# A change to a kernel

A Trainium2 kernel in raw Bass. Each change is traced through the code before it is run; then its result is given, and at the end why.

## The inputs

From the reference program:

~~~python
D_MODEL = 1024
BATCH = 1
SEQ = 256
DEPTH = 1
CHUNK = 128
N_SGU_GROUPS = 8
SGU_WIDTH = D_MODEL
SGU_GROUP_DIM = SGU_WIDTH // N_SGU_GROUPS
N_HEADS = 8
HEAD_DIM = 128
ATTN_WIDTH = N_HEADS * HEAD_DIM
Q_BLOCK = 128
D_FF = -(-8 * D_MODEL // (3 * 256)) * 256
EPS = 1e-6
_IN_SIZES = (SGU_WIDTH, SGU_WIDTH, ATTN_WIDTH, ATTN_WIDTH, ATTN_WIDTH, D_MODEL, D_MODEL, N_HEADS)
IN_WIDTH = sum(_IN_SIZES)
IN_SPLITS = tuple(int(s) for s in np.cumsum(_IN_SIZES)[:-1])
GRID_W = 64
N_MEM = 256
HEAD_DIM_2 = 64
MIX_WIDTH = D_MODEL
POOL_WIDTH = MIX_WIDTH // 4
POOL_WINDOWS = (2, 4, 8, 16)
POOL_GROUP = POOL_WIDTH // len(POOL_WINDOWS)
MLSTM_WIDTH = MIX_WIDTH // 4
MLSTM_HEADS = MLSTM_WIDTH // HEAD_DIM_2
MLSTM_CHUNK = 128
MLSTM_CONV = 5
ATTN_Q_WIDTH = MIX_WIDTH // 2
ATTN_Q_HEADS = ATTN_Q_WIDTH // HEAD_DIM_2
ATTN_KV_HEADS = ATTN_Q_HEADS // 4
ATTN_KV_WIDTH = ATTN_KV_HEADS * HEAD_DIM_2
ROPE_THETA = 10000.0
IN_COLS = sum(IN_SPLITS_2)
CA_HEADS = 4
N_EXPERTS = 16
def setup_inputs(seed=0):
    out = dict(first_inputs(seed))
    for name, value in second_inputs(seed + 1).items():
        if name != "x":
            out[name + "_2"] = value
    return out
def setup_inputs(seed=0):
    import zlib
    import numpy as np
    out = dict(_drawn_inputs(seed))
    spreads = {}
    factors = {'norm_mix_g_2': 2.904,
     'pool_scale_2': 4.181,
     'mlstm_norm_g_2': 6.765,
     'q_norm_g_2': 8.0,
     'k_norm_g_2': 8.0,
     'norm_mem_g_2': 8.0,
     'norm_ffn_g_2': 3.372}
    for name, (base, spread) in spreads.items():
        noise = np.random.default_rng([zlib.crc32(name.encode()), seed]).standard_normal(out[name].shape)
        drawn = base * np.exp(spread * noise) if base else spread * noise
        out[name] = jnp.asarray(drawn.astype(out[name].dtype))
    for name, factor in factors.items():
        out[name] = (out[name] * factor).astype(out[name].dtype)
    return out
~~~

## The kernel

This version passes the check below. Parts that the changes do not touch are left out, as marked.

~~~python
from contextlib import ExitStack
import concourse.bass as bass
from concourse import mybir
F32 = mybir.dt.float32
F32R = mybir.dt.float32r
U8 = mybir.dt.uint8
U32 = mybir.dt.uint32
ACT = mybir.ActivationFunctionType
ALU = mybir.AluOpType
AX = mybir.AxisListType
P = 128
T = 256
D = 1024
KD = 8
UNIT = 2048
NSPLIT = 4
NRAW = 3
NCON = 1072
EPS = 1e-6
NEG = -1e30
class Line:
    def __init__(self, sem):
        self.sem = sem
        self.ops = []
    def do(self, fn, after):
        self.ops.append((fn, [t for t in after if t is not None]))
        return self, len(self.ops) - 1
class Load:
    def __init__(self, sem, value):
        self.sem = sem
        self.value = value
# ... lines 32 to 34 left out
        for _, after in line.ops:
# ... lines 36 to 45 left out
        def run(eng):
            seen = {}
            for i, (fn, after) in enumerate(line.ops):
                for t in after:
                    sem, value = (t.sem, t.value) if isinstance(t, Load) else (t[0].sem, counts[id(t[0]), t[1]])
                    if seen.get(id(sem), 0) < value:
                        eng.wait_ge(sem, value)
                        seen[id(sem)] = value
                ins = fn(eng)
                if (id(line), i) in wanted:
                    ins.then_inc(line.sem, 1)
# ... lines 57 to 59 left out
def program(nc, io, out):
    ctx = ExitStack()
    with ctx:
        build(nc, ctx, io, out)
def build(nc, ctx, io, out):
    def place(name, shape, dt, at):
        with ExitStack() as below:
            if at:
                below.enter_context(nc.sbuf_tensor(name + "_at", [P, at], U8))
            return below.enter_context(nc.sbuf_tensor(name, shape, dt))
    def sem(name):
        return ctx.enter_context(nc.semaphore(name))
    pe, act_l, dve, pool, sp = lines = [Line(sem("s_" + n)) for n in ("pe", "act", "dve", "pool", "sp")]
    def mm(out_, lhsT, rhs, start, stop, *after):
        return pe.do(lambda e: e.matmul(out_, lhsT, rhs, start=start, stop=stop), after)
    def tr(out_, in_, *after):
        return pe.do(lambda e: e.transpose(out_, in_, ident[:, :]), after)
    def act(out_, in_, func, *after, **kw):
        return act_l.do(lambda e: e.activation(out_, in_, func, **kw), after)
    def tt(out_, a, b, op, *after):
        return dve.do(lambda e: e.tensor_tensor(out_, a, b, op), after)
    def ts(out_, a, s1, s2, op0, op1, *after):
        if op1 is None:
            return dve.do(lambda e: e.tensor_scalar(out_, a, s1, None, op0=op0), after)
        return dve.do(lambda e: e.tensor_scalar(out_, a, s1, s2, op0=op0, op1=op1), after)
    def stt(out_, a, s, b, op0, op1, *after):
        return dve.do(lambda e: e.scalar_tensor_tensor(out=out_, in0=a, scalar=s, in1=b, op0=op0, op1=op1), after)
    def ttr(out_, a, b, scale, init, op0, op1, acc, *after):
        return dve.do(lambda e: e.tensor_tensor_reduce(out_, a, b, scale, init, op0, op1, acc), after)
    def copy(out_, a, *after):
        return dve.do(lambda e: e.tensor_copy(out_, a), after)
    def scan2(out_, a, b, op0, op1, *after):
        return dve.do(lambda e: e.tensor_tensor_scan(out_, a, b, 0.0, op0, op1), after)
    def reduce(out_, a, op, *after):
        return dve.do(lambda e: e.tensor_reduce(out_, a, AX.X, op), after)
    def scan(out_, a, op, *after):
        return dve.do(lambda e: e.tensor_tensor_scan(out_, a, a, 0.0, op, op), after)
    def power(out_, a, *after):
        n = a.shape[1]
        return pool.do(lambda e: e.tensor_tensor(out_, a, MH[:, 0:n], ALU.pow), [mh, *after])
    def fill(tile, value, *after):
        return pool.do(lambda e: e.memset(tile, value), after)
    def top8(value, place_, table, more, *after):
        m = dve.do(lambda e: e.max(value, table), after)
        i = dve.do(lambda e: e.max_index(place_, value, table), [m])
        return m, i, dve.do(lambda e: e.match_replace(table, value, table, -1.0), [i]) if more else None
    def recip(out_, a, *after):
        return dve.do(lambda e: e.reciprocal(out_, a), after)
    def load(line, dst, src, s, value, *after):
        line.do(lambda e: e.dma_start(dst, src).then_inc(s, 16), after)
        return Load(s, value)
    def at(kb):
        return int(kb * 1024)
    X = place("X", [P, 2, D], F32, 0)
    CON = place("CON", [P, NCON], F32, at(8))
    SM = place("SM", [P, 256], F32, at(14.5))
    SMALL = at(15.5)
    BF = place("BF", [P, 1], F32, SMALL)
    GBC = place("GBC", [P, 1], F32, SMALL + 16)
    SGC = place("SGC", [P, 8], F32, SMALL + 320)
    MH = place("MH", [P, 16], F32, SMALL + 352)
    XTH = place("XTH", [P, KD, T], F32R, at(16))
    XTL = place("XTL", [P, KD, T], F32R, at(24))
    RAW = [place(f"RAW{i}", [P, UNIT], F32, at(32 + 8 * i)) for i in range(NRAW)]
    SPH = [place(f"SPH{i}", [P, UNIT], F32R, at(56 + 16 * i)) for i in range(NSPLIT)]
    SPL = [place(f"SPL{i}", [P, UNIT], F32R, at(64 + 16 * i)) for i in range(NSPLIT)]
    XN = place("XN", [P, 2, D], F32, at(120))
    G = [place(f"G{i}", [P, D], F32, at(128 + 4 * i)) for i in range(2)]
    QT = place("QT", [P, 8, T], F32, at(136))
    KT = place("KT", [P, 8, T], F32, at(144))
    VA = place("VA", [P, 2, D], F32, at(152))
    MTH = place("MTH", [P, 8, T], F32R, at(144))
    MTL = place("MTL", [P, 8, T], F32R, at(152))
    TGB = place("TGB", [P, 8, T], F32, at(160))
    TGA = place("TGA", [P, 8, T], F32, at(168))
    WT = place("WT", [P, 8, P], F32, at(176))
    BSP = place("BSP", [P, 8, P], F32, at(180))
    AH = [place(f"AH{i}", [P, T], F32R, at(184 + i)) for i in range(2)]
    SN = [place(f"SN{i}", [P, 384], F32, at(187 + 1.5 * i)) for i in range(2)]
    PR = [place(f"PR{i}", [P, 384], F32, at(190 + 1.5 * i)) for i in range(2)]
    PT = [place(f"PT{i}", [P, 384], F32, at(193 + 1.5 * i)) for i in range(2)]
    TMP = [place(f"TMP{i}", [P, T], F32, at(196 + i)) for i in range(3)]
    HTH = place("HTH", [P, 8, T], F32R, at(144))
    HTL = place("HTL", [P, 8, T], F32R, at(152))
    MEMH = place("MEMH", [P, KD, T], F32R, at(160))
    MEML = place("MEML", [P, KD, T], F32R, at(168))
    FT = [place(f"FT{i}", [P, T], F32, at(176 + i)) for i in range(4)]
    MEM = place("MEM", [P, 2, D], F32, at(186))
    JUNK = place("JUNK", [P, D], F32, at(203))
    CK = place("CK", [P, 4, T], F32, at(199))
    CV = place("CV", [P, 2, 512], F32, at(203))
    RW = place("RW", [P, KD, 16], F32, at(207))
    AG = place("AG", [P, 2, 4, T], F32, at(120))
    QKG = place("QKG", [P, 640], F32, at(128))
    NG = place("NG", [P, T], F32, at(130.5))
    GS = at(131.5)
    CW = place("CW", [P, 4, 5], F32, GS)
    PSC = place("PSC", [P, 2], F32, GS + 80)
    UP = place("UP", [P, 2, T], F32, at(132))
    DT = place("DT", [P, 2, T], F32, at(134))
    CI = place("CI", [P, 4, 260], F32, at(136))
    CO = place("CO", [P, 4, T], F32, at(140.25))
    QK = place("QK", [P, 4, T], F32, at(144.25))
    MV = place("MV", [P, 2, 4, 65], F32, at(148.25))
    MO = place("MO", [P, 2, T], F32, at(150.5))
    AQK = place("AQK", [P, 2, 640], F32, at(152.5))
    AV = place("AV", [P, 2, P], F32, at(157.5))
    CTH = place("CTH", [P, 8, T], F32R, at(16))
    CTL = place("CTL", [P, 8, T], F32R, at(24))
    RT = place("RT", [P, 640], F32, at(176.5))
    QKT = place("QKT", [P, 5, T], F32, at(179))
    EX = [place(f"EX{i}", [P, 384], F32, at(184 + 1.5 * i)) for i in range(3)]
    GWR = place("GWR", [P, D], F32, at(180))
    GWH = place("GWH", [P, D], F32R, at(184))
    GWL = place("GWL", [P, D], F32R, at(188))
    HN = place("HN", [P, 4, 64], F32, at(190))
    HS = place("HS", [P, 2, T], F32, at(191))
    PWB = place("PWB", [P, 2, P], F32, at(193))
    LG = [place(f"LG{i}", [P, T], F32, at(176.5 + i)) for i in range(2)]
    MT2 = place("MT2", [P, T], F32, at(194))
    BC = place("BC", [P, T], F32, at(195))
    MS = place("MS", [P, T], F32, at(196))
    NAC = place("NAC", [P, 2, P], F32, at(197))
    SP_ = [place(f"SP{i}", [P, 512], F32, at(136 + 2 * i)) for i in range(4)]
    ST_ = [place(f"ST{i}", [P, 512], F32, at(120 + 2 * i)) for i in range(4)]
    CQ = place("CQ", [P, 4, T], F32, at(144.25))
    OTH = place("OTH", [P, 4, T], F32R, at(24))
    OTL = place("OTL", [P, 4, T], F32R, at(28))
    WFR = place("WFR", [P, D], F32, at(132))
    WFH = place("WFH", [P, D], F32R, at(160))
    WFL = place("WFL", [P, D], F32R, at(164))
    CL = place("CL", [P, T], F32R, at(199))
    CR = place("CR", [P, T], F32R, at(200))
    PIOTA = place("PIOTA", [P, 2], F32, SMALL + 416)
    HT = place("HT", [P, KD, T], F32, at(16))
    XS = place("XS", [P, KD, 512], F32, at(16))
    HH = place("HH", [P, 2, D], F32R, at(32))
    HL = place("HL", [P, 2, D], F32R, at(40))
    SEL = place("SEL", [P, 2, 512], F32R, at(48))
    IOTA = place("IOTA", [P, T], F32, at(52))
    AFT = place("AFT", [16, T], F32, at(53))
    IDXU = place("IDXU", [16, 32], U32, at(54))
    IDXF = place("IDXF", [16, 32], F32, at(54) + 128)
    GATE = place("GATE", [16, 32], F32, at(54) + 256)
    AFF = place("AFF", [P, 2, 16], F32, at(54) + 384)
    COLS = place("COLS", [P, 2, 16], F32, at(54) + 512)
    GF = place("GF", [P, D], F32, at(32))
    YT = place("YT", [P, D], F32, at(36))
    BD = place("BD", [16, 16, 32], F32, at(199))
    REP = place("REP", [16, 2, 4, 32], F32, at(201))
    SG = place("SG", [P, 512], F32, at(199))
    HHT = place("HHT", [P, 4, P], F32, at(201))
    YS = place("YS", [P, 512], F32, at(203))
    GT = [place(f"GT{i}", [P, T], F32, at(205 + i)) for i in range(2)]
    RING = [place(f"RING{i}", [P, 4096], F32, at(55 + 16 * i)) for i in range(9)]
    PB = [ctx.enter_context(nc.psum_tensor(f"PB{i}", [P, 512], F32)) for i in range(8)]
    held = [[] for _ in range(8)]
    ident = CON[:, 0:128]
    MK = CON[:, 128:384]
    MKC = CON[:, 256:384]
    MKF = CON[:, 384:640]
    ROPE = CON[:, 640:896].rearrange("p (w t c) -> p w t c", w=2, t=2)
    ONE = CON[:, 896:1024]
    NEGI = CON[:, 1024:1064]
    HM = CON[:, 1064:1072]
    cols = iter(range(256))
    def small(n=1):
        c = [next(cols) for _ in range(n)]
        return SM[:, c[0]:c[0] + n]
# ... lines 229 to 233 left out
    def gain(i, name, *after):
        gains[i] += 16
        return load(act_l, G[i][:, :], io[name].rearrange("(a n) -> a n", a=1).to_broadcast([P, D]), s_g[i], gains[i], *after)
    def once(dst, src):
        load(act_l, dst, src, s_c, 0)
    def column(name):
        return io[name].rearrange("(n a) -> n a", a=1)
# ... lines 241 to 244 left out
    NU = io["wst"].shape[0]
    state = {"piece": 0, "loads": 0}
    raw_in = []
    raw_free = {}
    unit_free = {}
    parts = {}
    def stream_load():
        u = state["loads"]
        if u < NU:
            state["loads"] += 1
            raw_in.append(load(sp, RAW[u % NRAW][:, :], io["wst"][u], s_w[u % NRAW], 16 * (u // NRAW + 1),
                               *raw_free.get(u - NRAW, ())))
    stream_load()
    x_in.append(load(sp, X[:, 1, :], io["x"][P:T, :], s_x[1], 16))
    for _ in range(NRAW - 1):
        stream_load()
    def split_piece():
        u, q = divmod(state["piece"], 4)
        if u >= NU or (u >= NSPLIT and u - NSPLIT not in unit_free):
            return False
        state["piece"] += 1
        c = slice(512 * q, 512 * (q + 1))
        src = RAW[u % NRAW][:, c]
        hi = SPH[u % NSPLIT][:, c]
        lo = SPL[u % NSPLIT][:, c]
        free = unit_free.get(u - NSPLIT)
        h = act(hi, src, ACT.Copy, raw_in[u], free)
        l = tt(lo, src, hi.bitcast(F32), ALU.subtract, h, free)
        parts.setdefault(u, []).append(l)
        if q == 3:
            raw_free[u] = (h, l)
            stream_load()
        return True
    def bg(n):
        for _ in range(n):
            if not split_piece():
                return
    def unit(u):
        while len(parts.get(u, ())) < 4:
            assert split_piece(), u
        return SPH[u % NSPLIT], SPL[u % NSPLIT], parts[u]
    def mm3(out_, lh, ll, rh, rl, first, last, *after):
        mm(out_, ll, rh, first, False, *after)
        mm(out_, lh, rl, False, False)
        return mm(out_, lh, rh, False, last)
    def wblock(u, s, bank, ah, al, ready, ahead=2):
        hi, lo, got = unit(u)
        hv = hi[:, :].rearrange("p (k c) -> p k c", k=KD)
        lv = lo[:, :].rearrange("p (k c) -> p k c", k=KD)
        for k in range(KD):
            after = [got[k // 2], *ready] + (held[bank] if k == 0 else [])
            t = mm3(PB[bank][:, 0:T], hv[:, k, s * P:(s + 1) * P], lv[:, k, s * P:(s + 1) * P],
                    ah[:, k, :], al[:, k, :], k == 0, k == KD - 1, *after)
        if s == 1:
            unit_free[u] = t
        bg(ahead)
        return t
    def rpart(u, nk, k0, c0, bank, ah, al, tile, first, last, ready, width=512):
        hi, lo, got = unit(u)
        cw = UNIT // nk
        hv = hi[:, :].rearrange("p (k c) -> p k c", k=nk)
        lv = lo[:, :].rearrange("p (k c) -> p k c", k=nk)
        for k in range(nk):
            x = slice(tile * P, (tile + 1) * P)
            after = [got[(k * cw + c0) // 512], *ready] + (held[bank] if first and k == 0 else [])
            t = mm3(PB[bank][:, 0:width], ah[:, k0 + k, x], al[:, k0 + k, x],
                    hv[:, k, c0:c0 + width], lv[:, k, c0:c0 + width], first and k == 0, last and k == nk - 1, *after)
        return t
    def rchunk(u, banks, ah, al, ready):
        ts_ = []
        for t in range(2):
            for i in range(2):
                tok = rpart(u + i, 4, 4 * i, 0, banks[t], ah, al, t, i == 0, i == 1, ready[2 * t:2 * t + 2])
                if t == 1:
                    unit_free[u + i] = tok
                bg(2)
            ts_.append(tok)
        return ts_
    def rtile(uu, bank_, tile, ready):
        for i in range(2):
            tok = rpart(uu + i, 4, 4 * i, 0, bank_, XTH, XTL, tile, i == 0, i == 1, ready)
            if tile == 1:
                unit_free[uu + i] = tok
            bg(2)
        return tok
    def rsqrt(ms, *after):
        r = small()
        return r, power(r, ms, *after)
    def prenorm(t, g, ready, free=()):
        m = [small(), small()]
        hs = [slice(512 * i, 512 * i + 512) for i in range(2)]
        a = [act(XN[:, t, hs[i]], X[:, t, hs[i]], ACT.Square, ready[i], *free, scale=1.0 / 32, accum_out=m[i]) for i in range(2)]
        d = stt(m[0], m[0], EPS, m[1], ALU.add, ALU.add, *a)
        r, p = rsqrt(m[0], d)
        return [stt(XN[:, t, hs[i]], X[:, t, hs[i]], r, G[g[0]][:, hs[i]], ALU.mult, ALU.mult, p, g[1], ready[i]) for i in range(2)]
    def turn(src, t, ready, banks):
        res = []
        for j in range(2):
            b = banks[j]
            for i in range(4):
                k = 4 * j + i
                w = tr(PB[b][:, i * P:(i + 1) * P], src[:, t, k * P:(k + 1) * P], ready[j], id_in, *held[b])
            res.append(w)
        return res
    def split_turned(t, turned, banks, hi, lo, free):
        res = []
        x = slice(t * P, (t + 1) * P)
        for j in range(2):
            ps = PB[banks[j]][:, :].rearrange("p (k c) -> p k c", k=4)
            h = act(hi[:, 4 * j:4 * j + 4, x], ps, ACT.Copy, turned[j], *free)
            l = tt(lo[:, 4 * j:4 * j + 4, x], ps, hi[:, 4 * j:4 * j + 4, x].bitcast(F32), ALU.subtract, h, *free)
            held[banks[j]] = [h, l]
            res.append(l)
        return res
    junk = [None, None]
    def postnorm(t, yb, g, ready):
        m = [small(), small()]
        hs = [slice(512 * i, 512 * i + 512) for i in range(2)]
        a, q = [], []
        for i in range(2):
            a.append(act(JUNK[:, hs[i]], PB[yb[i]][:, :], ACT.Square, *ready[i], junk[i], scale=1.0 / 32, accum_out=m[i]))
            junk[i] = a[i]
            q.append(tt(XN[:, t, hs[i]], PB[yb[i]][:, :], G[g[0]][:, hs[i]], ALU.mult, a[i], g[1]))
            held[yb[i]] = [q[i]]
        d = stt(m[0], m[0], EPS, m[1], ALU.add, ALU.add, *a)
        r, p = rsqrt(m[0], d)
        return [stt(X[:, t, hs[i]], XN[:, t, hs[i]], r, X[:, t, hs[i]], ALU.mult, ALU.add, p, q[i]) for i in range(2)]
    n0 = prenorm(0, (0, g_mix), [x_in[0]] * 2)
    xt = split_turned(0, turn(XN, 0, n0, (0, 1)), (0, 1), XTH, XTL, [])
    bg(4)
    n1 = prenorm(1, (0, g_mix), [x_in[1]] * 2)
# ... lines 376 to 389 left out
    def bank():
        nb[0] += 1
        return nb[0] % 4
# ... lines 393 to 403 left out
        held[4] = [z]
# ... lines 405 to 415 left out
    def fox_scores(h):
        i = h % 2
        free = fox.get(("qk", h - 2))
        a = ts(AH[i][:, :], CL[:, :].bitcast(F32), HM[:, h:h + 1], None, ALU.mult, None, *lf, free)
        b = 4 + i
        S = PB[b]
# ... lines 422 to 430 left out
        held[b] = [d0, d1]
# ... lines 432 to 436 left out
        n0 = ts(PR[i][:, 0:P], PR[i][:, 0:P], ri[:, 0:1], 0.5, ALU.mult, ALU.mult, r)
        n1 = ts(PR[i][:, P:384], PR[i][:, P:384], ri[:, 1:2], 0.5, ALU.mult, ALU.mult, r)
        fox["p", h] = (n0, n1)
    def fox_turn(h):
        i = h % 2
        for j in range(3):
            w = tr(PB[6][:, j * P:(j + 1) * P], PR[i][:, j * P:(j + 1) * P], *fox["p", h], *held[6])
        fox["tr", h] = w
        a = act(PT[i][:, :], PB[6][:, 0:384], ACT.Copy, w, fox.get(("pv", h - 2)))
        held[6] = [a]
        fox["pt", h] = a
    def fox_values(h):
        i = h % 2
        mm(PB[7][:, 0:T], VA[:, 0, h * P:(h + 1) * P], PT[i][:, 0:T], True, False, fox["pt", h], *v_ok[h], *held[7])
        w = mm(PB[7][:, P:T], VA[:, 1, h * P:(h + 1) * P], PT[i][:, T:384], False, True)
        fox["pv", h] = w
        c = copy(QT[:, h, :], PB[7][:, 0:T], w, fox["qk", h])
        held[7] = [c]
        yb_ok[h] = c
    def fox_slot(i, lo, hi):
        if lo <= i - 2 < hi:
            fox_values(i - 2)
        if lo <= i - 1 < hi:
            fox_turn(i - 1)
        if lo <= i < hi:
            fox_scores(i)
# ... lines 463 to 489 left out
    for dst, tok in ((TGB, tgb), (TGA, tga)):
# ... lines 491 to 507 left out
        bk = [bank(), bank()]
# ... lines 509 to 528 left out
    def sgu(g):
        b = 4 + g % 2
        for c in range(2):
            w = mm(PB[b][:, c * P:(c + 1) * P], XN[:, c, g * P:(g + 1) * P], WT[:, g, :], True, True,
                   vn[c], keep, *(held[b] if c == 0 else []))
        m = stt(TMP[g % 2][:, :].rearrange("p (c t) -> p c t", c=2), PB[b][:, 0:T].rearrange("p (c t) -> p c t", c=2),
                SGC[:, g:g + 1], BSP[:, g, :].unsqueeze(1).to_broadcast([P, 2, P]), ALU.mult, ALU.add, w, con_in,
                mixed.get(g - 2))
        held[b] = [m]
        mixed[g] = stt(TGA[:, g, :], TGA[:, g, :], 1.0, TMP[g % 2][:, :], ALU.add, ALU.mult, tga[g], m)
    mt = {}
    gu_free = None
    for b in range(8):
        bk = bank()
# ... lines 543 to 545 left out
        held[bk] = [a]
# ... lines 547 to 549 left out
        mt[b] = tt(MTL[:, b, :], QT[:, b, :], MTH[:, b, :].bitcast(F32), ALU.subtract, h)
    u += 4
    xt_read = w
# ... lines 553 to 556 left out
    for t in range(2):
        memx += split_turned(t, memt[t], (2 * t, 2 * t + 1), MEMH, MEML, [gu_free])
    def w_out_tile(t, ah, al, ready, first_unit, done=None):
        res = []
        for n in range(2):
            for i in range(2):
                uu = first_unit + 2 * n + i
                tok = rpart(uu, 4, 4 * i, 0, 4 + 2 * t + n, ah, al, t, i == 0, i == 1, ready)
                if t == 1:
                    unit_free[uu] = tok
                    if n == 0:
                        bg(4)
            res.append([tok])
        return res
# ... lines 571 to 573 left out
    n0 = prenorm(0, (0, g_ffn), x0)
    y1 = w_out_tile(1, MTH, MTL, mts, u)
    u += 4
    w_out_done = y1[1][0]
    t0 = turn(XN, 0, n0, (0, 1))
    x1 = postnorm(1, (6, 7), (1, g_post), y1)
    xt = split_turned(0, t0, (0, 1), XTH, XTL, [xt_read])
    n1 = prenorm(1, (0, g_ffn), x1)
    for b in range(4):
        bk = 2 + b % 2
        w = wblock(u + b // 2, b % 2, bk, MEMH, MEML, memx)
        a = act(CK[:, b, :], PB[bk][:, 0:T], ACT.Copy, w)
        held[bk] = [a]
    u += 2
    t1 = turn(XN, 1, n1, (0, 1))
    xt += split_turned(1, t1, (0, 1), XTH, XTL, [xt_read])
    g_fpost = gain(1, "ffn_post_g", *x1)
    g_nmix = gain(0, "norm_mix_g_2", *n1)
# ... lines 592 to 595 left out
    hid, hfree, ffn_read = {}, {}, [None]
    def ffn_up(f, uu):
        b0, b1 = 2 * (f % 2), 2 * (f % 2) + 1
        w0 = wblock_ffn(uu, 0, b0)
# ... lines 600 to 603 left out
        held[b0] = [a]
        m = tt(FT[2 + f % 2][:, :], s[:, :], PB[b1][:, 0:T], ALU.mult, w1, a, hid.get(("lo", f - 2)))
        held[b1] = [m]
        hid["m", f] = m
        h = act(HTH[:, f % 8, :], FT[2 + f % 2][:, :], ACT.Copy, m, hfree.get(f - 8))
        hid["lo", f] = tt(HTL[:, f % 8, :], FT[2 + f % 2][:, :], HTH[:, f % 8, :].bitcast(F32), ALU.subtract, h, hfree.get(f - 8))
    def wblock_ffn(uu, s, b):
        return wblock(uu, s, b, XTH, XTL, xt)
    def ffn_down(f, uu, kk, tile, nf):
        hi, lo, got = unit(uu)
        x = slice(tile * P, (tile + 1) * P)
        for n in range(2):
            c = slice(kk * D + n * 512, kk * D + (n + 1) * 512)
            b = 4 + 2 * tile + n
            w = mm3(PB[b][:, :], HTH[:, f % 8, x], HTL[:, f % 8, x], hi[:, c], lo[:, c], f == 0, f == 21,
                    got[2 * kk + n], hid["lo", f], *(held[b] if f == 0 else []))
            nf.append(w)
        return w
    def gate_weights():
        for q in range(2):
            c = slice(512 * q, 512 * q + 512)
            h = act(GWH[:, c], GWR[:, c], ACT.Copy, gw_in)
            l = tt(GWL[:, c], GWR[:, c], GWH[:, c].bitcast(F32), ALU.subtract, h)
        return l
    f = 0
    for g in range(5):
# ... lines 630 to 632 left out
        for uu in gu_units:
# ... lines 634 to 636 left out
        if g < 4:
            for i in range(2):
# ... lines 639 to 643 left out
                unit_free[u + i] = w
                bg(2)
            u += 2
    def last_downs(t):
        for i in range(3):
            for kk in range(2):
                nf = []
                w = ffn_down(16 + 2 * i + kk, u + i, kk, t, nf)
            if t == 1:
                unit_free[u + i] = w
                if i == 0:
                    bg(4)
        return [[nf[0]], [nf[1]]]
    xt_read = ffn_read[0]
    y0 = last_downs(0)
    x0 = postnorm(0, (4, 5), (1, g_fpost), y0)
    n0 = prenorm(0, (0, g_nmix), x0)
    y1 = last_downs(1)
    ffn_done = y1[1][0]
    u += 3
    s_c2 = sem("s_c2")
    def once2(dst, src, *after):
        load(act_l, dst, src, s_c2, 0, *after)
    def row(name, n):
        return io[name].rearrange("(a n) -> a n", a=1).to_broadcast([P, n])
    t0 = turn(XN, 0, n0, (0, 1))
    x1 = postnorm(1, (6, 7), (1, g_fpost), y1)
    xt0 = split_turned(0, t0, (0, 1), XTH, XTL, [xt_read])
    n1 = prenorm(1, (0, g_nmix), x1)
    uq, ub, uc, ua = u, u + 2, u + 4, u + 6
    u += 8
    q_t = [rtile(uq, 2, 0, xt0)]
    b_t = [rtile(ub, 3, 0, xt0)]
    t1 = turn(XN, 1, n1, (0, 1))
    xt1 = split_turned(1, t1, (0, 1), XTH, XTL, [xt_read])
    xt = xt0 + xt1
    once2(QKG[:, :], row("qkg", 640), *n1)
    once2(NG[:, :], row("ng", T), *n1)
    once2(CW[:, :, :], io["cw"], *n1)
    once2(PSC[:, :], io["psc"], *n1)
    once2(PWB[:, :, :], io["pwb"], memx[-1], ffn_done)
    once2(AG[:, :, :, :], io["ag"], *t1)
    c2_in = Load(s_c2, 96)
    ones = fill(MV[:, :, :, 64:65], 1.0, ffn_done)
    edge = fill(CI[:, :, 0:2], 0.0, ffn_done)
    edge = fill(CI[:, :, 258:260], 0.0, ffn_done)
    ghv = GWH[:, :].rearrange("p (k c) -> p k c", k=KD)
    glv = GWL[:, :].rearrange("p (k c) -> p k c", k=KD)
    for k in range(KD):
        w = mm3(PB[6][:, 0:T], ghv[:, k, :], glv[:, k, :], XTH[:, k, :], XTL[:, k, :], k == 0, k == KD - 1, gw_split, *xt, *held[6])
    f = slice(64, 128)
    gp = PB[6]
    a = act(LG[0][f, :], gp[f, 0:T], ACT.Abs, w, ffn_done, bias=GBC[f, :])
    z = ts(LG[1][f, :], gp[f, 0:T], GBC[f, :], 0.0, ALU.add, ALU.min, a, ffn_done)
    a = act(LG[0][f, :], LG[0][f, :], ACT.Exp, a, scale=-1.0)
    a = act(LG[0][f, :], LG[0][f, :], ACT.Ln, a, bias=1.0)
    rev = slice(None, None, -1)
    fw, bw = slice(64, 96), slice(96, 128)
    b1 = scan2(BC[fw, :], LG[1][fw, :], LG[0][fw, :], ALU.add, ALU.subtract, a, z)
    b2 = scan2(BC[bw, rev], LG[1][bw, rev], LG[0][bw, rev], ALU.add, ALU.subtract, a, z)
    al = stt(MT2[0:64, :], gp[0:64, 0:T], GBC[0:64, :], BC[f, :], ALU.add, ALU.subtract, b1, b2)
    held[6] = [al]
    m1 = scan(MS[fw, :], MT2[0:32, :], ALU.max, al)
    m2 = scan(MS[bw, rev], MT2[32:64, rev], ALU.max, al)
    mt = tt(MT2[f, :], MS[f, :], BC[f, :], ALU.add, m1, m2)
    def rotary(t, wq_, wb_, qb, bb):
        a0 = act(AQK[:, t, 0:512], PB[qb][:, :], ACT.Copy, wq_, ffn_done)
        held[qb] = [a0]
        a1 = act(AQK[:, t, 512:640], PB[bb][:, T:384], ACT.Copy, wb_)
        a2 = act(AV[:, t, :], PB[bb][:, 384:512], ACT.Copy, wb_)
        a3 = act(MO[:, t, :], PB[bb][:, 0:T], ACT.Tanh, wb_, scale=0.5)
        held[bb] = [a1, a2, a3]
        return [a0, a1], a2, a3
    heads = 10
    rt_free = [a]
    def rotate(t, ready):
        v = AQK[:, t, :].rearrange("p (h c) -> p h c", h=heads)
        rt = RT[:, :].rearrange("p (h c) -> p h c", h=heads)
        ms, r = small(heads), small(heads)
        a = act(RT[:, :], AQK[:, t, :], ACT.Square, *ready, *rt_free)
        d = reduce(ms, rt, ALU.add, a)
        d = ts(ms, ms, 1.0 / 64, EPS, ALU.mult, ALU.add, d)
        p = power(r, ms, d)
        x = tt(v, v, r.unsqueeze(2).to_broadcast([P, heads, 64]), ALU.mult, p, a)
        x = tt(AQK[:, t, :], AQK[:, t, :], QKG[:, :], ALU.mult, x, c2_in)
        pair = v.rearrange("p h (c w) -> p h c w", w=2)
        sn = ROPE[:, 1, t, :].rearrange("p (c w) -> p c w", w=2).unsqueeze(1).to_broadcast([P, heads, 32, 2])
        cs = ROPE[:, 0, t, :].unsqueeze(1).to_broadcast([P, heads, 64])
        y = [tt(rt.rearrange("p h (c w) -> p h c w", w=2)[:, :, :, i], pair[:, :, :, 1 - i], sn[:, :, :, i], ALU.mult, x, d)
             for i in range(2)]
        x = tt(v, v, cs, ALU.mult, *y)
        x = tt(AQK[:, t, :], AQK[:, t, :], RT[:, :], ALU.add, x)
        rt_free[:] = [x]
        return x
    qkt_ok = []
    def turn_qk(t, x, banks):
        for c in range(5):
            bk = banks[c // 4]
            w = tr(PB[bk][:, (c % 4) * P:(c % 4 + 1) * P], AQK[:, t, c * P:(c + 1) * P], x, *held[bk])
        y = slice(t * P, (t + 1) * P)
        a = act(QKT[:, 0:4, y], PB[banks[0]][:, :].rearrange("p (c x) -> p c x", c=4), ACT.Copy, w, gw_read)
        a2 = act(QKT[:, 4, y], PB[banks[1]][:, 0:P], ACT.Copy, w)
        held[banks[0]] = [a]
        held[banks[1]] = [a2]
        qkt_ok.extend([a, a2])
    gw_read = w
    aq0, av0, mo0 = rotary(0, q_t[0], b_t[0], 2, 3)
    q_t.append(rtile(uq, 4, 1, xt1))
    for t in range(2):
        w = tr(PB[7][:, t * P:(t + 1) * P], MT2[:, t * P:(t + 1) * P], mt, *held[7])
    pt = PB[7][:, 0:T].rearrange("p (t c) -> p t c", t=2)
    nac = copy(NAC[:, :, 0:64], pt[:, :, 0:64], w)
    em = act(NAC[:, :, 64:128], pt[:, :, 64:128], ACT.Exp, nac, scale=-1.0)
    held[7] = [nac, em]
    r0 = rotate(0, aq0)
    b_t.append(rtile(ub, 5, 1, xt1))
    aq1, av1, mo1 = rotary(1, q_t[1], b_t[1], 4, 5)
    av_ok, mo_ok = [av0, av1], [mo0, mo1]
    conv, qk_ok = {}, {}
    def conv_block(b):
        bk = b % 2
        w = wblock(uc + b // 2, b % 2, bk, XTH, XTL, xt)
        a = act(CI[:, b, 2:258], PB[bk][:, 0:T], ACT.Copy, w, edge)
        held[bk] = [a]
        c = ts(CO[:, b, :], CI[:, b, 0:T], CW[:, b, 0:1], None, ALU.mult, None, a, c2_in, edge)
        for j in range(1, 5):
            c = stt(CO[:, b, :], CI[:, b, j:j + T], CW[:, b, j:j + 1], CO[:, b, :], ALU.mult, ALU.add, c)
        a = act(QK[:, b, :], CO[:, b, :], ACT.Tanh, c, ffn_done, scale=0.5)
        qk_ok[b] = stt(QK[:, b, :], QK[:, b, :], 1.0, CO[:, b, :], ALU.add, ALU.mult, a)
    conv_block(0)
    turn_qk(0, r0, (2, 3))
    conv_block(1)
    r1 = rotate(1, aq1)
    conv_block(2)
    conv_block(3)
    turn_qk(1, r1, (2, 3))
    og = None
    for t in range(2):
        og = stt(MO[:, t, :], MO[:, t, :], 1.0, NG[:, :], ALU.add, ALU.mult, mo_ok[t], c2_in)
    up_ok, mv_ok = [], []
    for t in range(2):
        w = rtile(ua, 6 + t, t, xt[2 * t:2 * t + 2])
        a = act(UP[:, t, :], PB[6 + t][:, 0:T], ACT.Copy, w, *x1)
        m = act(MV[:, t, :, 0:64], PB[6 + t][:, T:512].rearrange("p (h d) -> p h d", h=4), ACT.Copy, w, ones)
        held[6 + t] = [a, m]
        up_ok.append(a)
        mv_ok.append(m)
    xt_read = w
    ct = {}
    def to_concat(k, src, ready):
        h = act(CTH[:, k, :], src, ACT.Copy, *ready, xt_read)
        l = tt(CTL[:, k, :], src, CTH[:, k, :].bitcast(F32), ALU.subtract, h, xt_read)
        ct[k] = l
        return [h, l]
    def pool_mixer():
        for pr in range(2):
            for s in range(2):
                for g in (2 * pr, 2 * pr + 1):
                    w = mm(PB[pr][64 * (g % 2):64 * (g % 2) + 64, 0:T], UP[:, s, 64 * g:64 * g + 64], AG[:, s, g, :],
                           s == 0, s == 1, c2_in, *up_ok, *held[pr])
            c = copy(DT[:, pr, :], PB[pr][:, 0:T], w, *x1)
# ... lines 805 to 815 left out
    def half(i):
        return slice(64 * (i % 2), 64 * (i % 2) + 64)
# ... lines 818 to 833 left out
        held[bs[0]] = held[bs[1]] = e
        st["e", i] = (e, rs)
    def attn_norm(i):
        e, rs = st["e", i]
        r = recip(rs, rs, *e)
        st["p", i] = [ts(SP_[2 * (i % 2) + j][:, t * T:t * T + T], SP_[2 * (i % 2) + j][:, t * T:t * T + T],
                         rs[:, 2 * j + t:2 * j + t + 1], None, ALU.mult, None, r) for j in range(2) for t in range(2)]
# ... lines 841 to 853 left out
    def attn_values(i):
        for s in range(2):
            for j in range(2):
                w = mm(PB[6][half(j), 0:T], AV[:, s, half(j)], ST_[2 * (i % 2) + j][:, s * T:s * T + T], s == 0, s == 1,
                       *st["pt", i], *av_ok, *held[6])
        st["pv", i] = w
        held[6] = to_concat(2 + i, PB[6][:, 0:T], [w])
    def scan_scores(h):
        r = half(h)
        qb, kb = h // 2, 2 + h // 2
        S, NB = PB[7], PB[0]
# ... lines 865 to 882 left out
        held[0] = [e0]
    def scan_weights(h):
        S = PB[7]
        for d in range(2):
            ex = EX[(2 * h + d) % 3]
            sv = S[:, P:512] if d == 0 else S[:, 0:384]
            st["a", h, d] = stt(ex[:, :], ex[:, :], 1.0 / 32, sv, ALU.mult, ALU.mult, st["x", h, d], st["s", h])
        held[7] = [st["a", h, 1]]
    def scan_values(h):
        O = PB[1]
        fi, bi = (2 * h) % 3, (2 * h + 1) % 3
        f_, b_ = EX[fi], EX[bi]
        def o(c):
            return O[:, 65 * c:65 * c + 65]
# ... lines 897 to 913 left out
        held[1] = [x]
# ... lines 915 to 936 left out
    for b in range(2):
        for t in range(2):
            w = tr(PB[b][:, t * P:(t + 1) * P], HS[:, t, b * P:(b + 1) * P], x, *held[b])
        held[b] = to_concat(6 + b, PB[b][:, 0:T], [w])
    def add_tile(t, ready, bank_=None):
        b = 4 + 2 * t if bank_ is None else bank_
        res = []
        for n in range(2):
            c = slice(n * 512, (n + 1) * 512)
            d = tt(X[:, t, c], X[:, t, c], PB[b + n][:, :], ALU.add, *ready[n])
            held[b + n] = [d]
            res.append(d)
        return res
# ... lines 950 to 953 left out
    n0 = prenorm(0, (1, g_mem), x0, [pool_done])
    y1 = w_out_tile(1, CTH, CTL, cts, u)
    u += 4
    w_out2_done = y1[1][0]
    t0 = turn(XN, 0, n0, (0, 1))
    x1 = add_tile(1, y1)
    n1 = prenorm(1, (1, g_mem), x1)
    xt = split_turned(0, t0, (0, 1), XTH, XTL, [w_out2_done])
# ... lines 962 to 968 left out
    t1 = turn(XN, 1, n1, (0, 1))
# ... lines 970 to 973 left out
    SC = P ** -0.5
    def ca_query(b):
        w = wblock(u + b // 2, b % 2, b % 2, XTH, XTL, xt)
        a = act(CQ[:, b, :], PB[b % 2][:, 0:T], ACT.Copy, w, w_out2_done)
        held[b % 2] = [a]
        cq_ok[b] = a
# ... lines 980 to 989 left out
        held[b] = e
# ... lines 991 to 993 left out
    def ca_turn(i):
        b = 4 + i % 2
        for t in range(2):
            for s in range(2):
                w = tr(PB[b][:, s * T + t * P:s * T + t * P + P], SP_[i][:, t * T + s * P:t * T + s * P + P], *ca["p", i], *held[b])
        a = act(ST_[i][:, :], PB[b][:, :], ACT.Copy, w, *t1)
        held[b] = [a]
        ca["pt", i] = a
    def ca_values(i):
        b = 6 + i % 2
        mm(PB[b][:, 0:T], CV[:, 0, P * i:P * i + P], ST_[i][:, 0:T], True, False, ca["pt", i], *cv_ok, *held[b])
        w = mm(PB[b][:, 0:T], CV[:, 1, P * i:P * i + P], ST_[i][:, T:512], False, True)
        h = act(OTH[:, i, :], PB[b][:, 0:T], ACT.Copy, w, cq_ok[3])
        l = tt(OTL[:, i, :], PB[b][:, 0:T], OTH[:, i, :].bitcast(F32), ALU.subtract, h, cq_ok[3])
        held[b] = [h, l]
        ot[i] = l
# ... lines 1010 to 1016 left out
    xt_read = w
# ... lines 1018 to 1041 left out
    NR = len(RING)
# ... lines 1043 to 1048 left out
    def chunk_src(n):
        e, i = divmod(n, 12)
        return io["wgu"][8 * e + i] if i < 8 else io["wdn"][4 * e + i - 8]
    def ring_load(*after):
        n = ring["n"]
        if n >= 16 * 12:
            return
        ring["n"] += 1
        i = order[n % NR]
        chunk_slot.append(i)
        chunk_in.append(load(sp, RING[i][:, :], chunk_src(n), s_r[i], 16 * (n // NR + 1), *after))
# ... lines 1060 to 1088 left out
    held[4] = ex
# ... lines 1090 to 1094 left out
    held[5] = [x]
# ... lines 1096 to 1102 left out
    held[6] = sel
    for j, src in enumerate((IDXF, GATE)):
# ... lines 1105 to 1108 left out
    held[7] = [cols_ok]
# ... lines 1110 to 1118 left out
        held[b] = [a]
# ... lines 1120 to 1125 left out
    for e in range(16):
        x = slice(32 * e, 32 * e + 32)
        for k in range(KD):
            n = 12 * e + k
            W = RING[chunk_slot[n]]
# ... lines 1131 to 1137 left out
        held[0] = [a]
        m = tt(SG[:, :], SG[:, :], PB[1][:, :], ALU.mult, a)
        held[1] = [m]
# ... lines 1141 to 1144 left out
        held[2] = [h]
        g = GT[e % 2]
        gt = ts(g[:, :], IOTA[:, :], COLS[:, 0, e:e + 1], COLS[:, 1, e:e + 1], ALU.is_equal, ALU.mult, iota_in, cols_ok, gt_free.get(e - 2))
        for i in range(4):
            n = 12 * e + 8 + i
            W = RING[chunk_slot[n]]
# ... lines 1151 to 1158 left out
        held[3] = [y]
# ... lines 1160 to 1179 left out
_OUTS = [((1, 256, 1024), 'float32')]
def lay_out(inputs):
    import numpy as np
    def tiles(w, k, c):
        return np.ascontiguousarray(w.reshape(k, P, c).transpose(1, 0, 2)).reshape(P, k * c)
    def w_chunk(w):
        return np.concatenate([tiles(w[:, 256 * i:256 * i + 256], 8, 256) for i in range(2)], axis=1)
    def r_chunk(w):
        return tiles(w, 8, 512)
    def rope_tables():
        pos = np.arange(T)
        f32 = np.float32
        inv = f32(10000.0) ** (-np.arange(16, dtype=f32) / f32(16))
        ang = np.concatenate([(pos // 64).astype(f32)[:, None] * inv, (pos % 64).astype(f32)[:, None] * inv], axis=1)
        c = np.repeat(np.cos(ang), 2, axis=1)
        s = np.repeat(np.sin(ang), 2, axis=1) * np.tile(np.array([-1, 1], f32), 32)
        both = np.stack([c, s]).astype(f32).reshape(2, 2, P, 64)
        return both.transpose(2, 0, 1, 3).reshape(P, 256)
    def pool_bands():
        s, t = np.arange(T)[:, None], np.arange(T)[None, :]
        out = []
        for win in (2, 4, 8, 16):
            lo, hi = np.clip(t - win // 2, 0, T), np.clip(t + win // 2, 0, T)
            out.append(((s >= lo) & (s < hi)) / (hi - lo) - (s == t))
        return np.stack(out, axis=1).astype(np.float32).reshape(2, P, 4, T).transpose(1, 0, 2, 3)
# ... lines 1205 to 1219 left out
    def gu_chunk(j):
        cols = [m[:, P * f:P * f + P] for f in (2 * j, 2 * j + 1) for m in (wg, wu)]
        return w_chunk(np.concatenate(cols, axis=1))
    def d_chunk(j):
        rows = wd[512 * j:512 * j + 512]
        return tiles(rows, len(rows) // P, 1024)
# ... lines 1226 to 1254 left out
    def spread(w, places):
        out = np.zeros((w.shape[0], P), w.dtype)
        for c, where in enumerate(places):
            out[:, where] = w[:, c:c + 1]
        return out
# ... lines 1260 to 1262 left out
    return {
        "ag": pool_bands(),
        "qkg": np.concatenate([np.tile(a["q_norm_g_2"][0], 8), np.tile(a["k_norm_g_2"][0], 2)]),
# ... lines 1266 to 1275 left out
        "iota": np.tile(np.arange(T, dtype=np.float32), (P, 1)),
# ... lines 1277 to 1294 left out
def kernel(**inputs):
# ... lines 1296 to 1301 left out
    for name, a in lay_out(inputs).items():
        a = _np.ascontiguousarray(a)
        arrays[f"in_{name}_dram"] = a
        io[name] = nc.dram_tensor(f"in_{name}_dram", a.shape, _mybir.dt.from_np(a.dtype), kind="ExternalInput").ap()
    out = nc.dram_tensor("out_0_dram", _OUTS[0][0], F32, kind="ExternalOutput").ap()
# ... lines 1307 to 1310 left out
~~~

## The check

Each version is built for the chip and then run in the instruction-level simulator with its race detector on. The run must end, and the outputs must be finite and agree with the reference within bounds. A version can fail by a data race, a semaphore race, a deadlock, NaN or inf, wrong values, a read of memory that it has not written, or a refusal by the build. The simulator fills memory that was never written with NaN and refuses most reads of bytes that still belong to an earlier tile.

## Change 1, to the kernel above

~~~diff
--- before.py
+++ after.py
@@ -258,7 +258,7 @@
     x_in.append(load(sp, X[:, 1, :], io["x"][P:T, :], s_x[1], 16))
     for _ in range(NRAW - 1):
         stream_load()
-    def split_piece():
+    def split_piece(low=dve):
         u, q = divmod(state["piece"], 4)
         if u >= NU or (u >= NSPLIT and u - NSPLIT not in unit_free):
             return False
@@ -269,15 +269,15 @@
         lo = SPL[u % NSPLIT][:, c]
         free = unit_free.get(u - NSPLIT)
         h = act(hi, src, ACT.Copy, raw_in[u], free)
-        l = tt(lo, src, hi.bitcast(F32), ALU.subtract, h, free)
+        l = low.do(lambda e: e.tensor_tensor(lo, src, hi.bitcast(F32), ALU.subtract), [h, free])
         parts.setdefault(u, []).append(l)
         if q == 3:
-            raw_free[u] = (h, l)
+            raw_free[u] = (h, *parts[u][::-1])
             stream_load()
         return True
-    def bg(n):
-        for _ in range(n):
-            if not split_piece():
+    def bg(n, on_pool=0):
+        for i in range(n):
+            if not split_piece(pool if i >= n - on_pool else dve):
                 return
     def unit(u):
         while len(parts.get(u, ())) < 4:
@@ -314,18 +314,20 @@
         ts_ = []
         for t in range(2):
             for i in range(2):
-                tok = rpart(u + i, 4, 4 * i, 0, banks[t], ah, al, t, i == 0, i == 1, ready[2 * t:2 * t + 2])
+                tok = rpart(u + i, 4, 4 * i, 0, banks[t], ah, al, t, i == 0, i == 1, ready[2 * t + i:2 * t + i + 1])
                 if t == 1:
                     unit_free[u + i] = tok
                 bg(2)
             ts_.append(tok)
         return ts_
-    def rtile(uu, bank_, tile, ready):
+    def rtile(uu, bank_, tile, ready, ahead=2, between=None):
         for i in range(2):
-            tok = rpart(uu + i, 4, 4 * i, 0, bank_, XTH, XTL, tile, i == 0, i == 1, ready)
+            tok = rpart(uu + i, 4, 4 * i, 0, bank_, XTH, XTL, tile, i == 0, i == 1, ready[i:i + 1])
             if tile == 1:
                 unit_free[uu + i] = tok
-            bg(2)
+            bg(ahead)
+            if between and i == 0:
+                between()
         return tok
     def rsqrt(ms, *after):
         r = small()
@@ -644,8 +646,10 @@
                 unit_free[u + i] = w
                 bg(2)
             u += 2
-    def last_downs(t):
+    def last_downs(t, between=None):
         for i in range(3):
+            if i == 2 and between:
+                between()
             for kk in range(2):
                 nf = []
                 w = ffn_down(16 + 2 * i + kk, u + i, kk, t, nf)
@@ -658,7 +662,8 @@
     y0 = last_downs(0)
     x0 = postnorm(0, (4, 5), (1, g_fpost), y0)
     n0 = prenorm(0, (0, g_nmix), x0)
-    y1 = last_downs(1)
+    t0 = []
+    y1 = last_downs(1, lambda: t0.extend(turn(XN, 0, n0, (0, 1))))
     ffn_done = y1[1][0]
     u += 3
     s_c2 = sem("s_c2")
@@ -666,15 +671,16 @@
         load(act_l, dst, src, s_c2, 0, *after)
     def row(name, n):
         return io[name].rearrange("(a n) -> a n", a=1).to_broadcast([P, n])
-    t0 = turn(XN, 0, n0, (0, 1))
+    xt0 = split_turned(0, t0, (0, 1), XTH, XTL, [xt_read])
     x1 = postnorm(1, (6, 7), (1, g_fpost), y1)
-    xt0 = split_turned(0, t0, (0, 1), XTH, XTL, [xt_read])
-    n1 = prenorm(1, (0, g_nmix), x1)
     uq, ub, uc, ua = u, u + 2, u + 4, u + 6
     u += 8
-    q_t = [rtile(uq, 2, 0, xt0)]
-    b_t = [rtile(ub, 3, 0, xt0)]
-    t1 = turn(XN, 1, n1, (0, 1))
+    q_t = [rtile(uq, 2, 0, xt0, 0)]
+    bg(4, 1)
+    n1 = prenorm(1, (0, g_nmix), x1)
+    bg(4, 1)
+    t1 = []
+    b_t = [rtile(ub, 3, 0, xt0, 0, lambda: t1.extend(turn(XN, 1, n1, (0, 1))))]
     xt1 = split_turned(1, t1, (0, 1), XTH, XTL, [xt_read])
     xt = xt0 + xt1
     once2(QKG[:, :], row("qkg", 640), *n1)
@@ -687,25 +693,27 @@
     ones = fill(MV[:, :, :, 64:65], 1.0, ffn_done)
     edge = fill(CI[:, :, 0:2], 0.0, ffn_done)
     edge = fill(CI[:, :, 258:260], 0.0, ffn_done)
-    ghv = GWH[:, :].rearrange("p (k c) -> p k c", k=KD)
-    glv = GWL[:, :].rearrange("p (k c) -> p k c", k=KD)
-    for k in range(KD):
-        w = mm3(PB[6][:, 0:T], ghv[:, k, :], glv[:, k, :], XTH[:, k, :], XTL[:, k, :], k == 0, k == KD - 1, gw_split, *xt, *held[6])
-    f = slice(64, 128)
-    gp = PB[6]
-    a = act(LG[0][f, :], gp[f, 0:T], ACT.Abs, w, ffn_done, bias=GBC[f, :])
-    z = ts(LG[1][f, :], gp[f, 0:T], GBC[f, :], 0.0, ALU.add, ALU.min, a, ffn_done)
-    a = act(LG[0][f, :], LG[0][f, :], ACT.Exp, a, scale=-1.0)
-    a = act(LG[0][f, :], LG[0][f, :], ACT.Ln, a, bias=1.0)
-    rev = slice(None, None, -1)
-    fw, bw = slice(64, 96), slice(96, 128)
-    b1 = scan2(BC[fw, :], LG[1][fw, :], LG[0][fw, :], ALU.add, ALU.subtract, a, z)
-    b2 = scan2(BC[bw, rev], LG[1][bw, rev], LG[0][bw, rev], ALU.add, ALU.subtract, a, z)
-    al = stt(MT2[0:64, :], gp[0:64, 0:T], GBC[0:64, :], BC[f, :], ALU.add, ALU.subtract, b1, b2)
-    held[6] = [al]
-    m1 = scan(MS[fw, :], MT2[0:32, :], ALU.max, al)
-    m2 = scan(MS[bw, rev], MT2[32:64, rev], ALU.max, al)
-    mt = tt(MT2[f, :], MS[f, :], BC[f, :], ALU.add, m1, m2)
+    def scan_gates():
+        ghv = GWH[:, :].rearrange("p (k c) -> p k c", k=KD)
+        glv = GWL[:, :].rearrange("p (k c) -> p k c", k=KD)
+        for k in range(KD):
+            w = mm3(PB[6][:, 0:T], ghv[:, k, :], glv[:, k, :], XTH[:, k, :], XTL[:, k, :], k == 0, k == KD - 1, gw_split, *xt, *held[6])
+        f = slice(64, 128)
+        gp = PB[6]
+        a = act(LG[0][f, :], gp[f, 0:T], ACT.Abs, w, ffn_done, bias=GBC[f, :])
+        z = ts(LG[1][f, :], gp[f, 0:T], GBC[f, :], 0.0, ALU.add, ALU.min, a, ffn_done)
+        a = act(LG[0][f, :], LG[0][f, :], ACT.Exp, a, scale=-1.0)
+        a = act(LG[0][f, :], LG[0][f, :], ACT.Ln, a, bias=1.0)
+        rev = slice(None, None, -1)
+        fw, bw = slice(64, 96), slice(96, 128)
+        b1 = scan2(BC[fw, :], LG[1][fw, :], LG[0][fw, :], ALU.add, ALU.subtract, a, z)
+        b2 = scan2(BC[bw, rev], LG[1][bw, rev], LG[0][bw, rev], ALU.add, ALU.subtract, a, z)
+        al = stt(MT2[0:64, :], gp[0:64, 0:T], GBC[0:64, :], BC[f, :], ALU.add, ALU.subtract, b1, b2)
+        held[6] = [al]
+        m1 = scan(MS[fw, :], MT2[0:32, :], ALU.max, al)
+        m2 = scan(MS[bw, rev], MT2[32:64, rev], ALU.max, al)
+        mt = tt(MT2[f, :], MS[f, :], BC[f, :], ALU.add, m1, m2)
+        return w, m1, m2, mt
     def rotary(t, wq_, wb_, qb, bb):
         a0 = act(AQK[:, t, 0:512], PB[qb][:, :], ACT.Copy, wq_, ffn_done)
         held[qb] = [a0]
@@ -715,7 +723,7 @@
         held[bb] = [a1, a2, a3]
         return [a0, a1], a2, a3
     heads = 10
-    rt_free = [a]
+    rt_free = [ffn_done]
     def rotate(t, ready):
         v = AQK[:, t, :].rearrange("p (h c) -> p h c", h=heads)
         rt = RT[:, :].rearrange("p (h c) -> p h c", h=heads)
@@ -724,6 +732,7 @@
         d = reduce(ms, rt, ALU.add, a)
         d = ts(ms, ms, 1.0 / 64, EPS, ALU.mult, ALU.add, d)
         p = power(r, ms, d)
+        yield
         x = tt(v, v, r.unsqueeze(2).to_broadcast([P, heads, 64]), ALU.mult, p, a)
         x = tt(AQK[:, t, :], AQK[:, t, :], QKG[:, :], ALU.mult, x, c2_in)
         pair = v.rearrange("p h (c w) -> p h c w", w=2)
@@ -734,7 +743,7 @@
         x = tt(v, v, cs, ALU.mult, *y)
         x = tt(AQK[:, t, :], AQK[:, t, :], RT[:, :], ALU.add, x)
         rt_free[:] = [x]
-        return x
+        yield x
     qkt_ok = []
     def turn_qk(t, x, banks):
         for c in range(5):
@@ -746,23 +755,22 @@
         held[banks[0]] = [a]
         held[banks[1]] = [a2]
         qkt_ok.extend([a, a2])
-    gw_read = w
     aq0, av0, mo0 = rotary(0, q_t[0], b_t[0], 2, 3)
-    q_t.append(rtile(uq, 4, 1, xt1))
-    for t in range(2):
-        w = tr(PB[7][:, t * P:(t + 1) * P], MT2[:, t * P:(t + 1) * P], mt, *held[7])
-    pt = PB[7][:, 0:T].rearrange("p (t c) -> p t c", t=2)
-    nac = copy(NAC[:, :, 0:64], pt[:, :, 0:64], w)
-    em = act(NAC[:, :, 64:128], pt[:, :, 64:128], ACT.Exp, nac, scale=-1.0)
-    held[7] = [nac, em]
-    r0 = rotate(0, aq0)
-    b_t.append(rtile(ub, 5, 1, xt1))
+    rot0 = rotate(0, aq0)
+    next(rot0)
+    q_t.append(rtile(uq, 4, 1, xt1, 0))
+    r0 = next(rot0)
+    bg(8, 2)
+    b_t.append(rtile(ub, 5, 1, xt1, 0))
+    gw_read, m1, m2, mt = scan_gates()
     aq1, av1, mo1 = rotary(1, q_t[1], b_t[1], 4, 5)
     av_ok, mo_ok = [av0, av1], [mo0, mo1]
+    rot1 = rotate(1, aq1)
+    next(rot1)
     conv, qk_ok = {}, {}
     def conv_block(b):
         bk = b % 2
-        w = wblock(uc + b // 2, b % 2, bk, XTH, XTL, xt)
+        w = wblock(uc + b // 2, b % 2, bk, XTH, XTL, xt, 0)
         a = act(CI[:, b, 2:258], PB[bk][:, 0:T], ACT.Copy, w, edge)
         held[bk] = [a]
         c = ts(CO[:, b, :], CI[:, b, 0:T], CW[:, b, 0:1], None, ALU.mult, None, a, c2_in, edge)
@@ -771,24 +779,33 @@
         a = act(QK[:, b, :], CO[:, b, :], ACT.Tanh, c, ffn_done, scale=0.5)
         qk_ok[b] = stt(QK[:, b, :], QK[:, b, :], 1.0, CO[:, b, :], ALU.add, ALU.mult, a)
     conv_block(0)
+    r1 = next(rot1)
+    conv_block(1)
     turn_qk(0, r0, (2, 3))
-    conv_block(1)
-    r1 = rotate(1, aq1)
+    bg(4, 1)
     conv_block(2)
+    bg(4, 1)
     conv_block(3)
-    turn_qk(1, r1, (2, 3))
-    og = None
     for t in range(2):
-        og = stt(MO[:, t, :], MO[:, t, :], 1.0, NG[:, :], ALU.add, ALU.mult, mo_ok[t], c2_in)
+        w = tr(PB[7][:, t * P:(t + 1) * P], MT2[:, t * P:(t + 1) * P], mt, *held[7])
+    pt = PB[7][:, 0:T].rearrange("p (t c) -> p t c", t=2)
+    nac = copy(NAC[:, :, 0:64], pt[:, :, 0:64], w)
+    em = act(NAC[:, :, 64:128], pt[:, :, 64:128], ACT.Exp, nac, scale=-1.0)
+    held[7] = [nac, em]
     up_ok, mv_ok = [], []
     for t in range(2):
-        w = rtile(ua, 6 + t, t, xt[2 * t:2 * t + 2])
+        w = rtile(ua, 6 + t, t, xt[2 * t:2 * t + 2], 0)
         a = act(UP[:, t, :], PB[6 + t][:, 0:T], ACT.Copy, w, *x1)
         m = act(MV[:, t, :, 0:64], PB[6 + t][:, T:512].rearrange("p (h d) -> p h d", h=4), ACT.Copy, w, ones)
         held[6 + t] = [a, m]
         up_ok.append(a)
         mv_ok.append(m)
+        if t == 0:
+            turn_qk(1, r1, (2, 3))
     xt_read = w
+    og = None
+    for t in range(2):
+        og = stt(MO[:, t, :], MO[:, t, :], 1.0, NG[:, :], ALU.add, ALU.mult, mo_ok[t], c2_in)
     ct = {}
     def to_concat(k, src, ready):
         h = act(CTH[:, k, :], src, ACT.Copy, *ready, xt_read)
~~~

### Trace

1. The diff, hunk by hunk.
- `split_piece(low=dve)`: the low-half subtraction into SPL may go to the Pool line. `raw_free[u]` becomes h plus all four part tokens. `bg(n, on_pool)` sends its last pieces to Pool.
- `rchunk`, `rtile`: per-half readiness, `ahead`, and a `between` callback.
- `last_downs`: a callback, used to place `turn(XN, 0, ...)` on banks 0 and 1.
- Block start: `split_turned` for tile 0 now precedes postnorm 1. n1 comes after q_t[0]. t1 is turned inside b_t[0].
- `scan_gates()` wraps the gate work (PB6, LG, BC, MS, MT2) and is called after b_t[1].
- `rt_free` starts at `[ffn_done]`. `rotate` becomes a generator touching RT, AQK and SM.
- rotate 0 moves before the gates, and rotate 1 is started right after them.
- Conv, the two `turn_qk` calls, NAC/em, the UP/MV tiles and og are reordered.

2. Does the Pool subtraction keep its sources alive? The operands `lo`, `src` and `hi.bitcast(F32)` are all SBUF, which Pool may use, and the lambda captures per-call locals. It waits `[h, free]`, and h waits `raw_in[u]`. For piece 3 of a unit, `raw_free[u] = (h, *parts[u][::-1])` holds parts 3, 2, 1, 0 on whichever lines they sit. The refill of RAW[u % 3] therefore waits for both Pool and DVE readers. PE waits `got[k // 2]` or `got[(k * cw + c0) // 512]`, indexed by piece, so a Pool token is waited on Pool's semaphore. Closed by those lines.

3. Can units deadlock? The last downs use U, U+1, U+2; then uq = U+3, ub = U+5, uc = U+7. A split of unit v needs v-4 in `unit_free`, otherwise `split_piece` returns False. Unit ub+1 = U+6 needs U+2, which `last_downs(1)` freed. The two `bg(4, 1)` calls can finish ub and ub+1. uc needs uq, freed by `rtile(uq, 4, 1, xt1, 0)`, and uc+1 needs uq+1, freed by the same call. `bg(8, 2)` then splits uc and uc+1, pieces 6 and 7 on Pool. Each wait names an already appended operation, so no cycle forms.

4. Does `ready[i:i + 1]` cover what each half reads? `rpart` with k0 = 4*i reads XTH and XTL blocks 4i..4i+3. `split_turned` entry j covers `4 * j:4 * j + 4`. Half 0 needs entry 0 and half 1 needs entry 1. The low token waits its h. Covered. For ua the slice `xt[2 * t:2 * t + 2]` is halved the same way.

5. Are the callbacks filled in time? t0 is extended at i == 2 of `last_downs(1)`, before `split_turned(0, t0, ...)`. t1 is extended after i == 0 of b_t[0], before `split_turned(1, t1, ...)`. Bank 0 and 1 writes wait `*held[b]`. AG shares 120 to 128 KiB with XN, and its load waits `*t1`, later on PE than t0. QKG and NG at 128 to 131.5 KiB replace G0 and wait `*n1`. Still ordered. s_c2 still receives six loads, 6 * 16 = 96.

6. RT and LG share bytes. RT is `at(176.5)` with 640 fp32 = 2560 bytes, so 176.5 to 179 KiB. LG[0] is 176.5 to 177.5 and LG[1] is 177.5 to 178.5. Both LG tiles lie wholly inside RT. In the version before, the gates came first. Then `nac` waited for the transpose that waited for `mt`, `em` waited for `nac` on ACT, and rotate's Square followed on ACT. That chain ordered the LG readers b1 and b2 before the RT write. The change moves the gates, rotates and `em`, so each crossing needs a new look.

7. First crossing: rotate 0, then the gates. `r0 = next(rot0)` appends DVE's final `tt(AQK[:, t, :], AQK[:, t, :], RT[:, :], ALU.add, x)`, which reads RT on all partitions. Then `scan_gates` appends on ACT `act(LG[0][f, :], gp[f, 0:T], ACT.Abs, w, ffn_done, ...)`, which writes partitions 64 to 127 of 176.5 to 177.5 KiB. What orders the read before the write?
- `ffn_done` is an earlier PE token.
- w comes from matmuls waiting `gw_split, *xt, *held[6]`. xt precedes rotate 0, and held[6] is the q of postnorm 1.
- The PE work between, `rtile(ub, 5, 1, xt1, 0)`, waits for ub's parts, xt1 and held[5], all appended before rotate 0's DVE work.
- ACT between holds eight Copy pieces of `bg(8, 2)`. They wait for `raw_in[uc]`, `raw_in[uc+1]` and the freed uq, uq+1. Those loads wait for `raw_free` of uq+1 and ub, also earlier.
No wait reaches r0's token. ACT and DVE are separate queues, so the read and the write are unordered.

8. Could the wait hide in DVE order? `z` on DVE writes LG[1] after r0 in DVE order, but it waits for Abs, not the reverse. Abs itself stays free. The Trainium skill's big-picture page says engines run in parallel and synchronise only through semaphores, so appending later on another line gives nothing. The open question of step 7 stays a fault.

9. Second crossing: the gates, then rotate 1. b1 and b2 on DVE read LG[1] and LG[0] after Ln. `rotate(1, aq1)` appends on ACT `act(RT[:, :], AQK[:, t, :], ACT.Square, *ready, *rt_free)`. ready is aq1, two ACT copies that wait for PE tiles q_t[1] and b_t[1]. rt_free is `[x]` of rotate 0, earlier on DVE than b1. After Ln, ACT runs only four copy/tanh operations of `rotary(1, ...)`, with PE waits already met, then Square. b1 and b2 run 256 elements each once Ln is done. Nothing makes Square wait for them: m1, m2 and mt are returned, but none is given to this rotate. The transposes and `em` that used to hold ACT back now stand after conv_block(3). This is a second write-after-read race on the same bytes.

10. Remaining places. QKT at 179 to 184 KiB overlaps GWR. `turn_qk` waits `gw_read`, assigned before its first call, and gw_read waits `gw_split`, the later of the GWR readers. The bank 7 transposes wait `mt` and `*held[7]`, and `held[7] = [nac, em]` guards `rtile(ua, 7, ...)`. Banks 2 and 3 are released by rotary 0 through held before `turn_qk(0, ...)`. og waits mo_ok and c2_in. scan_scores and scan_values are partly left out and are not judged.

11. Weighing. The order graph lacks edges at two places at least, whatever the timing: LG[0]'s Abs write against rotate 0's read of RT, then rotate 1's Square against b1 and b2. The first met is the former; the second has the narrower timing gap. Wrong values could follow but would come after the race. No build rule is broken and no deadlock was found. The forecast is a data race in SBUF between ACT and DVE over 176.5 to 179 KiB.

Verdict before the run: it fails with a data race (chance of passing: 6 in 100).

### Result

The version failed with a data race.

~~~text
RaceCondition: Single-core race (core 0)
WRITE(LG0) without proper synchronization with prior op READ(RT) which is DVE instruction #524, but this WRITE is only synchronized with DVE instructions through #516.
Prior Instruction I-8276 : DVE TensorTensor wait:S[s_dve]>=505 out=[dt.float32@AQK_set:[[1280, 128], [1, 640]]] in=[dt.float32@AQK_set:[[1280, 128], [1, 640]], dt.float32@RT_set:[[640, 128], [1, 640]]] op=AluOpType.add  update:S[s_dve]++1
Current Instruction I-6850 : ACT Activation wait:S[s_pe]>=183 out=[dt.float32@LG0_set+16384:[[256, 64], [1, 256]]] in=[dt.float32@PB6_set+32768:[[512, 64], [1, 256]], dt.float32@GBC_set+64:[[1, 64], [1, 1]], 1, 0] func=ActivationFunctionType.Abs  update:S[s_act]++1
~~~

## Trying a fix

Step 7 found it: the current ACT Abs writes LG0, covered only through DVE #516, while the prior DVE #524 is rotate 0's final RT read, `r0`. Abs needs `r0`. Step 9's twin needs `mt` before rotate 1's Square, since `mt` follows `b1` and `b2`.

~~~diff
--- before.py
+++ after.py
@@ -701,5 +701,5 @@
         f = slice(64, 128)
         gp = PB[6]
-        a = act(LG[0][f, :], gp[f, 0:T], ACT.Abs, w, ffn_done, bias=GBC[f, :])
+        a = act(LG[0][f, :], gp[f, 0:T], ACT.Abs, w, ffn_done, r0, bias=GBC[f, :])
         z = ts(LG[1][f, :], gp[f, 0:T], GBC[f, :], 0.0, ALU.add, ALU.min, a, ffn_done)
         a = act(LG[0][f, :], LG[0][f, :], ACT.Exp, a, scale=-1.0)
@@ -766,5 +766,5 @@
     aq1, av1, mo1 = rotary(1, q_t[1], b_t[1], 4, 5)
     av_ok, mo_ok = [av0, av1], [mo0, mo1]
-    rot1 = rotate(1, aq1)
+    rot1 = rotate(1, [*aq1, mt])
     next(rot1)
     conv, qk_ok = {}, {}
~~~

Abs now waits for rotate 0's last RT read, and rotate 1's Square waits through `mt` for both LG readers. `r0` and `mt` are assigned before use and name operations appended earlier, so no cycle or deadlock arises. No space or semaphore total moves. The remaining risk is another race that the first one hid, most likely against left-out lines after the reordered block. A pass is the likelier outcome. Chance of passing: 85 in 100.

The patched version passed the check.

The run confirms that the patched version passes the simulator's check; it was not run on a chip. The patch cures the fault and keeps the Pool pieces and the new order. `Abs` can no longer overlap the end of rotate 0, nor `Square` the gate scans. The `mt` edge was not tested alone, and it asks a little more than needed: `b2`'s token, returned from `scan_gates`, would cover both reads.

## Why change 1 failed

The deciding rule, that engines are ordered only by semaphores, is in the Trainium skill's big-picture page. A write over bytes that another engine reads must be ordered after the last read, by a wait on that read's token or by a chain of waits and queue order that reaches it.

In the original kernel the gates stood before both rotates, and the wait chain through `nac` and `em` protected the shared bytes.

A chip has the same missing order and could add gate values instead of rotary ones. Whether its timing would ever show this is not run.

The trace in hindsight. The forecast was right. Step 7 decided it, and step 8 rightly refuses list order across engines as an order.

Step 11 is false in "over 176.5 to 179 KiB": that is the whole of `RT`. `LG[0]` meets it over 176.5 to 177.5 KiB, and both `LG` tiles together only to 178.5 KiB.

The second race, of step 9, is not named by the message. The code supports it, but no run had the first race mended and this one left, so none shows it alone. The pass of the patched version bears out steps 2 to 5 and 10 for the simulator.

To carry over. When work on buffers that share bytes is reordered across engines, look in both directions for a wait, or a chain of waits and queue order, that leads from the last reader to the next writer.
